# A change to a kernel

A Trainium2 kernel in raw Bass. Each change is traced through the code before it is run; then its result is given, and at the end why.

## The inputs

From the reference program:

~~~python
D_MODEL = 1024
BATCH = 1
SEQ = 512
DEPTH = 2
N_MIXERS = 2
N_SSD_LAYERS = (DEPTH + 1) // 2
N_DSA_LAYERS = DEPTH // 2
EPS = 1e-6
SSD_EXPAND = 2
SSD_D_INNER = SSD_EXPAND * D_MODEL
SSD_HEAD_DIM = 64
SSD_HEADS = SSD_D_INNER // SSD_HEAD_DIM
SSD_GROUPS = 8
SSD_HEADS_PER_GROUP = SSD_HEADS // SSD_GROUPS
SSD_STATE = 128
SSD_CONV = 4
SSD_CHUNK = 128
SSD_GN = SSD_GROUPS * SSD_STATE
SSD_CONV_DIM = SSD_D_INNER + 2 * SSD_GN
SSD_PROJ = SSD_D_INNER + SSD_CONV_DIM + SSD_HEADS
ATT_HEADS = 16
ATT_KV_HEADS = 4
ATT_Q_PER_KV = ATT_HEADS // ATT_KV_HEADS
ATT_HEAD_DIM = 64
IDX_HEADS = 8
IDX_HEAD_DIM = 64
TOPK_MAX = 256
Q_BLOCK = 128
DSA_Q_END = ATT_HEADS * ATT_HEAD_DIM
DSA_K_END = DSA_Q_END + ATT_KV_HEADS * ATT_HEAD_DIM
DSA_V_END = DSA_K_END + ATT_KV_HEADS * ATT_HEAD_DIM
DSA_QI_END = DSA_V_END + IDX_HEADS * IDX_HEAD_DIM
DSA_KI_END = DSA_QI_END + IDX_HEAD_DIM
DSA_PROJ = DSA_KI_END + IDX_HEADS
MOE_GROUPS = 4
MOE_EXPERTS_PER_GROUP = 4
MOE_TOPK = 2
~~~

The reference program's inputs, by name, type and shape:

~~~text
x: float32 [1, 512, 1024]
c: float32 [1, 1024]
ada_w: float32 [2, 1024, 6144]
ada_b: float32 [2, 6144]
norm_mix: float32 [2, 1024]
norm_ffn: float32 [2, 1024]
ssd_w_in: float32 [1, 1024, 6176]
ssd_conv_w: float32 [1, 4, 4096]
ssd_conv_b: float32 [1, 4096]
ssd_dt_bias: float32 [1, 32]
ssd_a_log: float32 [1, 32]
ssd_d: float32 [1, 32]
ssd_norm: float32 [1, 2048]
ssd_w_out: float32 [1, 2048, 1024]
dsa_w_in: float32 [1, 1024, 2120]
dsa_q_norm: float32 [1, 64]
dsa_k_norm: float32 [1, 64]
dsa_w_out: float32 [1, 1024, 1024]
moe_w_group: float32 [2, 1024, 4]
moe_b_group: float32 [2, 4]
moe_w_expert: float32 [2, 1024, 16]
moe_b_expert: float32 [2, 16]
moe_w1: float32 [2, 16, 1024, 256]
moe_w3: float32 [2, 16, 1024, 256]
moe_w2: float32 [2, 16, 256, 1024]
~~~

## The kernel

This version passes the check below. Parts that the changes do not touch are left out, as marked.

~~~python
from contextlib import ExitStack
import numpy as np
import concourse.bass as bass
from concourse import mybir
F32 = mybir.dt.float32
I32 = mybir.dt.int32
ALU = mybir.AluOpType
ACT = mybir.ActivationFunctionType
AX = mybir.AxisListType
P = 128
D = 1024
SEQ = 512
NT = SEQ // P
KD = D // P
EPS = 1e-6
NEG = -1e30
TAKEN = -3e38
DI = 2048
G = 8
HEADS = 32
HD = 64
NS = 128
GC = DI // G
JH = HEADS // G
OFF_Z, OFF_X, OFF_B, OFF_C, OFF_DT = 0, DI, 2 * DI, 2 * DI + G * NS, 2 * DI + 2 * G * NS
CT = DI // P
CONV_TILES = (DI + 2 * G * NS) // P
GW = 2 * GC + 2 * NS
LOG1P_TERMS = 8
QH, KVH = 16, 4
IH = 8
TOPK = min(256, SEQ // 4)
QK_HEADS = QH + KVH
OFF_Q, OFF_K, OFF_V = 0, 1024, 1280
OFF_QI, OFF_KI, OFF_WI = 1536, 2048, 2112
NG, EG = 4, 4
NE = NG * EG
FH = 256
HALF = P // 2
NP = NE // 2
OVER = 2 * SEQ // (HALF + 1)
NB = NP + OVER
OVER_AT = tuple(range(HALF, SEQ, P))
ADA_SLOT = KD * D
EXPERT_SLOT = KD * 2 * FH + 2 * D
PER_USE = {
# ... lines 47 to 49 left out
    "pe_idx": 1, "d_idx": 1, "over_ids": 1,
    **{f"exp13_{s}": 32 * (NP // 2 + (OVER + 3 - s) // 4) for s in range(4)},
    **{f"exp2_{s}": 16 * (NP // 2 + (OVER + 3 - s) // 4) for s in range(4)},
    "y_stored_0": 16 * ((NB + 1) // 2), "y_stored_1": 16 * (NB // 2),
    "pe_t": 2 * NB, "t_ev0": NB, "t_ev1": NB, "pe_h": NB, "a_mt": NB, "d_hid": NB, "pe_ht": NB, "a_ht": NB, "pe_o": NB,
    "d_yo": NB, "yg_0": 32, "yg_1": 32, "yg_2": 32, "yg_3": 32,
}
CREDIT = ("pe_df", "pe_st", "pe_yt", "d_bt", "a_ex", "a_yn", "a_ye", "d_skip", "d_cb", "d_w", "d_y", "d_st", "d_mu",
          "d_ad", "p_y")
def build(nc, t):
    with ExitStack() as ctx:
        def sb(name, shape, dt=F32):
            return ctx.enter_context(nc.sbuf_tensor(name, shape, dt))
        sems = {}
        def sem(name):
            name = name.split(".")[0]
            if name not in sems:
                sems[name] = ctx.enter_context(nc.semaphore(name))
            return sems[name]
        def count(name, value):
            base, _, use = name.partition(".")
            if use:
                value = value + (int(use) - (base == "x_up")) * PER_USE[base]
            return value + (base in CREDIT)
        def due(value):
            return not isinstance(value, int) or value > 0
        def chunks_before(u):
            tt, kv = max(u, 0) // 4, max(u, 0) % 4
            return 4 * (tt * (tt + 1) // 2) + kv * (tt + 1)
        def credit(eng, names):
            for name in names:
                eng.sem_inc(sem(name), 1)
        bank = [ctx.enter_context(nc.psum_tensor(f"bank{i}", [P, 512], F32)) for i in range(8)]
        xn_dram = [nc.dram_tensor(f"xn_rows{l}", (SEQ, D), F32, kind="Internal").ap() for l in range(2)]
        y_dram = nc.dram_tensor("slot_rows", ((NB + 1) * P, D), F32, kind="Internal").ap()
# ... lines 85 to 89 left out
        after = sb("after", [P, P])
        before = sb("before", [P, P])
        causal = sb("causal", [P, P])
        ones = sb("ones", [P, P])
        iota = sb("iota", [P, P])
        iota_b = sb("iota_b", [P, NB])
        row64 = sb("row64", [P, NE])
        over_base = sb("over_base", [P, NE])
# ... lines 98 to 111 left out
            def __init__(self):
                self.at = 0
            def __call__(self, *shape, dt=F32):
                n = int(np.prod(shape))
                v = work[:, self.at:self.at + n]
                self.at += n
                assert self.at <= 18944, self.at
                if dt is not F32:
                    v = v.bitcast(dt)
                if len(shape) == 2:
                    v = v.rearrange("p (a b) -> p a b", b=shape[1])
                if len(shape) == 3:
                    v = v.rearrange("p (a b c) -> p a b c", b=shape[1], c=shape[2])
                return v
        xn_flat = xn[:].rearrange("p t d -> p (t d)")
        slot = [wts[:, i * EXPERT_SLOT:(i + 1) * EXPERT_SLOT] for i in range(4)]
        ada_buf = wts[:, 2 * EXPERT_SLOT:2 * EXPERT_SLOT + ADA_SLOT]
        hT_flat = wts[:, 2 * EXPERT_SLOT + ADA_SLOT:]
# ... lines 130 to 167 left out
        M = mv(2, NT, NE)
# ... lines 169 to 175 left out
        R = mv(8, P)
        Bm = mv(8, NB)
        idx = mv(NB, dt=I32)
        ovt = mv(OVER, NE)
        ovf = mv(OVER)
# ... lines 181 to 183 left out
        V = av(NT, KVH * HD)
# ... lines 185 to 189 left out
        PT = av(4, 4 * P)
# ... lines 191 to 203 left out
        sqs = xn_flat[:, 0:QK_HEADS * HD]
        w13 = [s[:, 0:KD * 2 * FH].rearrange("p (w k f) -> p w k f", w=2, k=KD) for s in slot]
        w2s = [s[:, KD * 2 * FH:].rearrange("p (k n) -> p k n", k=2) for s in slot]
        gw = [s.rearrange("p (k f) -> p k f", k=KD) for s in slot[0:2]]
        wo_ssd = [hT_flat[:, i * 2048:(i + 1) * 2048].rearrange("p (c n) -> p c n", c=2) for i in range(2)]
        ada = [ada_buf.rearrange("p (k n) -> p k n", k=KD), yT.rearrange("p c t -> p (c t)").rearrange("p (k n) -> p k n", k=KD)]
        late_sum = [zs[1].rearrange("p a b -> p (a b)"), work[:, upad_at:upad_at + D]]
        wq = [ada_buf[:, i * 4096:(i + 1) * 4096].rearrange("p (k f) -> p k f", k=KD) for i in range(2)]
        wkv = wts[:, 0:4096].rearrange("p (k f) -> p k f", k=KD)
        wqi = wts[:, 4096:8192].rearrange("p (k f) -> p k f", k=KD)
        wo_dsa = ada_buf.rearrange("p (c n) -> p c n", c=KD)
        w_in = t["ssd_w_in"][0].rearrange("(p k) n -> p k n", k=KD)
        ada_d = t["ada_w"].rearrange("l (p k) (j n) -> l j p k n", k=KD, j=6)
        dsa_in = t["dsa_w_in"][0].rearrange("(p k) n -> p k n", k=KD)
        def bc(ap, n):
            return ap.unsqueeze(2).broadcast_to([ap.shape[0], ap.shape[1], n])
        def rep(ap, n):
            return ap.unsqueeze(1).broadcast_to([ap.shape[0], n, ap.shape[1]])
        def row_bc(ap, n):
            return ap.rearrange("(o n) -> o n", o=1).broadcast_to([P, n])
        def overflow(eng, l):
            eng.wait_ge(sem(f"over_ids.{l}"), count(f"over_ids.{l}", 1))
            return eng.value_load(ovi[0:1, OVER:OVER + 1], min_val=0, max_val=OVER)
        def filled(eng, filling, ob):
            return eng.If(ob < filling)
        def top_up(eng, filling, per_block):
            for ob in range(OVER):
                with eng.If(filling < ob + 1):
                    for name, n in per_block:
                        eng.sem_inc(sem(name.format(par=ob % 2, slot=ob % 4)), n)
        block = ctx.enter_context(nc.Block())
        @block.sync
        def _(sp):
            def load_ada(i, buf, s):
                sp.dma_start(buf, ada_d[i // 6, i % 6]).then_inc(s, 16)
            def load_group(g, par):
                s = sem(f"group_w{par}")
                for dst, col, n in ((0, OFF_X, GC), (GC, OFF_B, NS), (GC + NS, OFF_C, NS), (GC + 2 * NS, OFF_Z, GC)):
                    sp.dma_start(gw[par][:, :, dst:dst + n], w_in[:, :, bass.DynSlice(g * n + col, n)]).then_inc(s, 16)
# ... lines 243 to 250 left out
            def ssd_loads(g, par, last):
                if not last:
                    sp.wait_ge(sem("pe_z"), g * NT + NT)
                    load_group(g + 2, par)
                sp.wait_ge(sem("pe_ad"), g + 1)
                load_ada(g + 3, ada[0], sem("ada_in"))
            def load_wo(n):
                sp.dma_start(wo_ssd[n % 2], t["ssd_w_out"][0, n * 256:(n + 1) * 256, :].rearrange("(c p) n -> p c n", p=P)
                             ).then_inc(sem(f"wo_in{n % 2}"), 16)
            def load_expert(l, e, s):
                for i, w in enumerate(("moe_w1", "moe_w3")):
                    src = t[w][l].rearrange("e (p k) f -> e p k f", k=KD)[bass.DynSlice(e, 1)].rearrange("o p k f -> (o p) k f")
                    sp.dma_start(w13[s][:, i], src).then_inc(sem(f"exp13_{s}.{l}"), 16)
            def load_w2(l, e, s):
                src = t["moe_w2"][l].rearrange("e (p k) n -> e p k n", k=2)[bass.DynSlice(e, 1)].rearrange("o p k n -> (o p) k n")
                sp.dma_start(w2s[s], src).then_inc(sem(f"exp2_{s}.{l}"), 16)
            for g in range(G):
                if g == G - 1:
                    sp.wait_ge(sem("pe_z"), NT * G)
                    for n in range(2):
                        load_wo(n)
                    for e in range(2):
                        load_expert(0, e, e)
                        load_w2(0, e, e)
                ssd_loads(g, g % 2, g >= G - 2)
                if g == 0:
                    for n in range(0, (OVER + 1) * P, SEQ):
                        rows = min(SEQ, (OVER + 1) * P - n)
                        sp.dma_start(y_dram[NP * P + n:NP * P + n + rows, :], t["x"][0, 0:rows, :]).then_inc(sem("rows_set"), 16)
            sp.wait_ge(sem("pe_wo"), 1)
            load_wo(2)
            sp.wait_ge(sem("d_late"), 1)
            load_ada(11, ada[0], sem("ada_in"))
            for n in range(3, 8):
                sp.wait_ge(sem("pe_wo"), n - 1)
                load_wo(n)
                if n == 5:
                    sp.wait_ge(sem("d_late"), 2)
                    load_expert(0, 2, 2)
                    load_w2(0, 2, 2)
            def moe_loads(l):
                sp.wait_ge(sem(f"pe_rt.{l}"), count(f"pe_rt.{l}", 1))
                load_expert(l, 3, 3)
                load_w2(l, 3, 3)
                with sp.Fori(0, NP // 2 - 1) as i:
                    for par in range(2):
                        sp.wait_ge(sem(f"pe_h.{l}"), count(f"pe_h.{l}", i * 2 + par + 1))
                        for side in range(2):
                            load_expert(l, i * 4 + 2 * par + side + 4, 2 * par + side)
                        sp.wait_ge(sem(f"pe_o.{l}"), count(f"pe_o.{l}", i * 2 + par + 1))
                        for side in range(2):
                            load_w2(l, i * 4 + 2 * par + side + 4, 2 * par + side)
                filling = overflow(sp, l)
                with sp.Fori(0, (OVER + 3) // 4) as i:
                    for q in range(4):
                        ob = i * 4 + q
                        with filled(sp, filling, ob):
                            e = sp.value_load(ovi[0:1, bass.DynSlice(ob, 1)], min_val=0, max_val=NE - 1)
                            freed = ob + NP - (1, 2, 2, 3)[q]
                            sp.wait_ge(sem(f"pe_h.{l}"), count(f"pe_h.{l}", freed))
                            load_expert(l, e, q)
                            sp.wait_ge(sem(f"pe_o.{l}"), count(f"pe_o.{l}", freed))
                            load_w2(l, e, q)
                return filling
            filling = moe_loads(0)
            sp.wait_ge(sem("x_up.2"), count("x_up.2", NT))
            top_up(sp, filling, (("exp13_{slot}", 32), ("exp2_{slot}", 16)))
            sp.dma_start(wqi, dsa_in[:, :, OFF_QI:OFF_QI + 512]).then_inc(sem("wqi_in"), 16)
            for i in range(2):
                sp.dma_start(kiw[:, :, i * HD:(i + 1) * HD], dsa_in[:, :, OFF_KI:OFF_KI + HD]).then_inc(sem("wqi_in"), 16)
                sp.dma_start(qkw[i * HD:(i + 1) * HD, 0:1], t["dsa_q_norm"].rearrange("o (d a) -> d (o a)", a=1)).then_inc(sem("wqi_in"), 16)
                sp.dma_start(qkw[i * HD:(i + 1) * HD, 1:2], t["dsa_k_norm"].rearrange("o (d a) -> d (o a)", a=1)).then_inc(sem("wqi_in"), 16)
            sp.dma_start(wiw, dsa_in[:, :, OFF_WI:OFF_WI + IH]).then_inc(sem("wqi_in"), 16)
            for i in range(2):
                sp.dma_start(wq[i], dsa_in[:, :, OFF_Q + i * 512:OFF_Q + (i + 1) * 512]).then_inc(sem("wq_in"), 16)
            sp.dma_start(wkv, dsa_in[:, :, OFF_K:OFF_K + 512]).then_inc(sem("wkv_in"), 16)
            sp.wait_ge(sem("pe_qkv"), NT)
            sp.dma_start(wo_dsa, t["dsa_w_out"][0].rearrange("(c p) n -> p c n", p=P)).then_inc(sem("wo_dsa_in"), 16)
            for e in range(2):
                load_expert(1, e, e)
                load_w2(1, e, e)
            sp.wait_ge(sem("pe_xo"), 2 * NT)
            load_expert(1, 2, 2)
            load_w2(1, 2, 2)
            moe_loads(1)
            for i in range(NT):
                sp.wait_ge(sem("x_up.4"), count("x_up.4", i + 1))
                sp.dma_start(t["out"][0, i * P:(i + 1) * P, :], x[:, i, :]).then_inc(sem("out_stored"), 16)
            sp.wait_ge(sem("out_stored"), 16 * NT)
        @block.gpsimd
        def _(pool):
            credit(pool, [n for n in CREDIT if n[0] == "p" and n[1] == "_"])
            def mask(tile, inside, fill, op, step):
                pool.memset(tile[:], inside)
                pool.drain()
                pool.affine_select(out=tile[:], in_=tile[:], compare_op=op, fill=fill, base=0,
                                   pattern=[[-step, P]], channel_multiplier=step)
            mask(ident, 0.0, 1.0, ALU.not_equal, 1)
            mask(upto, 1.0, 0.0, ALU.is_ge, -1)
            mask(after, 1.0, 0.0, ALU.is_gt, 1)
            mask(before, 1.0, 0.0, ALU.is_gt, -1)
            mask(causal, 0.0, NEG, ALU.is_ge, 1)
            pool.memset(ones[:], 1.0)
            pool.iota(iota[:], pattern=[[1, P]], base=0, channel_multiplier=0, allow_small_or_imprecise_dtypes=True)
            pool.iota(iota_b[:], pattern=[[P, NB]], base=0, channel_multiplier=0, allow_small_or_imprecise_dtypes=True)
            pool.iota(row64[:], pattern=[[HALF, NE]], base=0, channel_multiplier=0, allow_small_or_imprecise_dtypes=True)
            pool.iota(over_base[:], pattern=[[-HALF, NE]], base=NP * P - HALF, channel_multiplier=0, allow_small_or_imprecise_dtypes=True)
            pool.iota(tokid[:], pattern=[[P, NT]], base=0, channel_multiplier=1, allow_small_or_imprecise_dtypes=True)
            pool.iota(pref[:], pattern=[[0, NT], [-1, 4]], base=4, channel_multiplier=0, allow_small_or_imprecise_dtypes=True)
            pool.memset(expo[:], -0.5)
            pool.memset(epst[:], EPS)
            for i in range(2):
                pool.memset(upad[i][:, 0:3], 0.0)
            pool.drain().then_inc(sem("consts"), 1)
            def norm(i):
                pool.wait_ge(sem(f"n_sq.{i}"), count(f"n_sq.{i}", NT))
                pool.tensor_scalar(rstd[:, i], ssq[:, i], 1.0 / D, EPS, ALU.mult, ALU.add)
                pool.drain()
                pool.tensor_tensor(rstd[:, i], rstd[:, i], expo[:, 0:NT], ALU.pow).then_inc(sem(f"n_rs.{i}"), 1)
            norm(0)
            def params(gn, par):
                pool.tensor_copy(gp[par][:, 0:2, :], cwT[:, :, bass.DynSlice(gn * 2, 2)].rearrange("p a c -> p c a"))
                pool.tensor_copy(gp[par][:, 2:3, :], cwT[:, :, bass.DynSlice(gn + CT, 1)].rearrange("p a c -> p c a"))
                pool.tensor_copy(gp[par][:, 3:4, :], cwT[:, :, bass.DynSlice(gn + CT + G, 1)].rearrange("p a c -> p c a"))
                pool.tensor_copy(gn_w[par], nwT[:, bass.DynSlice(gn * 2, 2)])
                pool.drain().then_inc(sem("p_gp"), 1)
            def triangle(g, j, m):
                if due(m - 1):
                    pool.wait_ge(sem("pe_df"), count("pe_df", m - 1))
                pool.tensor_tensor(tria[j % 2], rep(upto[:], JH), bc(aa[:, j, bass.DynSlice(g * JH, JH)], P),
                                   ALU.mult).then_inc(sem("p_tri"), 1)
# ... lines 382 to 407 left out
            def group(g, par, last):
                if not last:
                    if due(g * NT):
                        pool.wait_ge(sem("a_ye"), count("a_ye", g * NT))
                    if due(g * NT):
                        pool.wait_ge(sem("d_mu"), count("d_mu", g * NT))
                    params(g + 1, 1 - par)
                for j in range(NT):
                    step(g, j, par, last)
# ... lines 417 to 421 left out
            def moe(l):
                norm(1 + 2 * l)
                pool.wait_ge(sem(f"xn_stored.{l}"), count(f"xn_stored.{l}", 16))
                pool.wait_ge(sem(f"d_idx.{l}"), count(f"d_idx.{l}", 1))
                filling = overflow(pool, l)
                def gather(b):
                    if due(2 * (b - 1)):
                        pool.wait_ge(sem(f"pe_t.{l}"), count(f"pe_t.{l}", 2 * (b - 1)))
                    pool.indirect_dma_start(xg[b % 2], None, xn_dram[l],
                                            bass.IndirectOffsetOnAxis(ap=idx[:, b:b + 1], axis=0)).then_inc(sem(f"gath{l}_{b % 2}"), 16)
                for b in range(NP):
                    gather(b)
                for b in range(NP, NB):
                    with pool.If(filling > b - NP):
                        gather(b)
                for i in range(2):
                    pool.wait_ge(sem(f"y_stored_{i}.{l}"), count(f"y_stored_{i}.{l}", 16 * (NP // 2)))
                for b in range(NP, NB):
                    with pool.If(filling > b - NP):
                        pool.wait_ge(sem(f"y_stored_{b % 2}.{l}"), count(f"y_stored_{b % 2}.{l}", 16 * (b // 2 + 1)))
                for tt in range(NT):
                    for c in range(2):
                        pool.indirect_dma_start(yg[tt][c], None, y_dram,
                                                bass.IndirectOffsetOnAxis(ap=sloti[:, c, tt:tt + 1], axis=0)
                                                ).then_inc(sem(f"yg_{tt}.{l}"), 16)
                return filling
# ... lines 448 to 456 left out
        def _(pe):
            credit(pe, [n for n in CREDIT if n[:2] == "pe"])
            def mm(out, lhsT, rhs, k, n):
                return pe.matmul(out, lhsT, rhs, start=(k == 0), stop=(k == n - 1))
            def ada_columns(rows, at=0):
                for k in range(KD):
                    last = pe.matmul(bank[7][:, GC + at + k:GC + at + k + 1], rows[:, k:D:KD], ones[:, 0:1], start=True, stop=True)
                return last
            def norm(i):
                pe.wait_ge(sem(f"n_xn.{i}"), count(f"n_xn.{i}", NT))
                for k in range(KD):
                    if k >= 2:
                        pe.wait_ge(sem(f"n_ev{k % 2}.{i}"), count(f"n_ev{k % 2}.{i}", k // 2))
                    for tt in range(NT):
                        last = pe.transpose(bank[k % 2][:, tt * P:(tt + 1) * P], xn[:, tt, k:D:KD], ident[:])
                    last.then_inc(sem(f"n_tr.{i}"), 1)
            def hT_ready(i):
                pe.wait_ge(sem(f"n_ev0.{i}"), count(f"n_ev0.{i}", KD // 2))
                pe.wait_ge(sem(f"n_ev1.{i}"), count(f"n_ev1.{i}", KD // 2))
            def gate(i, banks):
                for k in range(KD):
                    last = pe.matmul(bank[banks[k // 4]][:, (k % 4) * P:(k % 4 + 1) * P],
                                     modcol[:, 3 * i + 2, k:k + 1].broadcast_to([P, P]), ident[:], start=True, stop=True)
                    if k % 4 == 3:
                        last.then_inc(sem(f"pe_gate.{i}"), 1)
# ... lines 482 to 497 left out
            def project_x(gn, par, j):
                n = gn * NT + j
                if due(n - 1):
                    pe.wait_ge(sem("a_xe"), n - 1)
                for k in range(KD):
                    last = mm(bank[j % 2][:], gw[par][:, k, j * P:(j + 1) * P], hT[:, k, :], k, KD)
                last.then_inc(sem("pe_x"), 1)
            def project_z(gn, par, j):
                n = gn * NT + j
                if due(n):
                    pe.wait_ge(sem("d_zs"), n)
                for k in range(KD):
                    last = mm(bank[2][:, 0:GC], hT[:, k, j * P:(j + 1) * P],
                              gw[par][:, k, 2 * GC:], k, KD)
                last.then_inc(sem("pe_z"), 1)
# ... lines 513 to 557 left out
            def turn_y(g, j):
                m = g * NT + j
                pe.wait_ge(sem("a_yn"), count("a_yn", m + 1))
                pe.wait_ge(sem("a_ex"), count("a_ex", m + (2 if j < NT - 1 else 1)))
                for i in range(2):
                    last = pe.transpose(bank[4][:, i * P:(i + 1) * P], yn[:, i * P:(i + 1) * P], ident[:])
                last.then_inc(sem("pe_yt"), 1)
# ... lines 565 to 604 left out
            def project(c, tt):
                for hh in range(2):
                    last = mm(bank[2 * tt + hh][:], yT[:, c, tt * P:(tt + 1) * P],
                              wo_ssd[(c // 2) % 2][:, c % 2, hh * 512:(hh + 1) * 512], c, CT)
                return last
# ... lines 610 to 621 left out
            def moe(l):
# ... lines 623 to 636 left out
                for n in range(8):
                    last = mm(bank[6][:, 0:NB], R[:, n, :], Bm[:, n, :], n, 8)
                last.then_inc(sem(f"pe_idx.{l}"), 1)
                def turn_rows(b, par, n):
                    pe.wait_ge(sem(f"gath{l}_{par}"), count(f"gath{l}_{par}", n * 16 + 16))
                    for hh in range(2):
                        if due(b):
                            pe.wait_ge(sem(f"t_ev{hh}.{l}"), count(f"t_ev{hh}.{l}", b))
                        for k in range(4):
                            kk_ = hh * 4 + k
                            last = pe.transpose(bank[hh][:, k * P:(k + 1) * P], xg[par][:, kk_:D:KD], ident[:])
                        last.then_inc(sem(f"pe_t.{l}"), 1)
                def rows_ready(b):
                    pe.wait_ge(sem(f"t_ev0.{l}"), count(f"t_ev0.{l}", b + 1))
                    pe.wait_ge(sem(f"t_ev1.{l}"), count(f"t_ev1.{l}", b + 1))
                    if due(b - 1):
                        pe.wait_ge(sem(f"d_hid.{l}"), count(f"d_hid.{l}", b - 1))
                def up_pair(b, par, n):
                    rows_ready(b)
                    for side in range(2):
                        pe.wait_ge(sem(f"exp13_{2 * par + side}.{l}"), count(f"exp13_{2 * par + side}.{l}", n * 32 + 32))
                    for k in range(KD):
                        for side in range(2):
                            half = slice(side * HALF, (side + 1) * HALF)
                            last = mm(bank[2 + par][half, :], xgT[par][:, k, half], w13[2 * par + side][:, :, k, :], k, KD)
                    last.then_inc(sem(f"pe_h.{l}"), 1)
                def up_over(b, par, s, n):
                    rows_ready(b)
                    pe.wait_ge(sem(f"exp13_{s}.{l}"), count(f"exp13_{s}.{l}", n * 32 + 32))
                    for k in range(KD):
                        last = mm(bank[2 + par][:], xgT[par][:, k, :], w13[s][:, :, k, :], k, KD)
                    last.then_inc(sem(f"pe_h.{l}"), 1)
                def turn_hidden(b, par):
                    pe.wait_ge(sem(f"d_hid.{l}"), count(f"d_hid.{l}", b + 1))
                    if due(b):
                        pe.wait_ge(sem(f"a_ht.{l}"), count(f"a_ht.{l}", b))
                    for k in range(2):
                        last = pe.transpose(bank[4][:, k * P:(k + 1) * P], hid[:, k:FH:2], ident[:])
                    last.then_inc(sem(f"pe_ht.{l}"), 1)
                def hidden_ready(b):
                    pe.wait_ge(sem(f"a_ht.{l}"), count(f"a_ht.{l}", b + 1))
                    if due(b):
                        pe.wait_ge(sem(f"d_yo.{l}"), count(f"d_yo.{l}", b))
                def down_pair(b, par, n):
                    hidden_ready(b)
                    for side in range(2):
                        pe.wait_ge(sem(f"exp2_{2 * par + side}.{l}"), count(f"exp2_{2 * par + side}.{l}", n * 16 + 16))
                    for hh in range(2):
                        for k in range(2):
                            for side in range(2):
                                half = slice(side * HALF, (side + 1) * HALF)
                                last = mm(bank[6 + hh][half, :], hidT[:, k, half],
                                          w2s[2 * par + side][:, k, hh * 512:(hh + 1) * 512], k, 2)
                    last.then_inc(sem(f"pe_o.{l}"), 1)
                def down_over(b, s, n):
                    hidden_ready(b)
                    pe.wait_ge(sem(f"exp2_{s}.{l}"), count(f"exp2_{s}.{l}", n * 16 + 16))
                    for hh in range(2):
                        for k in range(2):
                            last = mm(bank[6 + hh][:], hidT[:, k, :], w2s[s][:, k, hh * 512:(hh + 1) * 512], k, 2)
                    last.then_inc(sem(f"pe_o.{l}"), 1)
                pe.wait_ge(sem(f"d_idx.{l}"), count(f"d_idx.{l}", 1))
                turn_rows(0, 0, 0)
                up_pair(0, 0, 0)
                turn_rows(1, 1, 0)
                up_pair(1, 1, 0)
                turn_hidden(0, 0)
                turn_rows(2, 0, 1)
                down_pair(0, 0, 0)
                def pair(i, turn_last):
                    for par in range(2):
                        b, n = i * 2 + par, i + par
                        up_pair(b, par, i)
                        turn_hidden(b - 1, 1 - par)
                        if par == 0 or turn_last:
                            turn_rows(b + 1, 1 - par, n)
                        down_pair(b - 1, 1 - par, n - 1)
                with pe.Fori(1, NP // 2 - 1) as i:
                    pair(i, True)
                pair(NP // 2 - 1, False)
                filling = overflow(pe, l)
                with filled(pe, filling, 0):
                    turn_rows(NP, 0, NP // 2)
                    up_over(NP, 0, 0, NP // 2)
                turn_hidden(NP - 1, 1)
                with filled(pe, filling, 1):
                    turn_rows(NP + 1, 1, NP // 2)
                down_pair(NP - 1, 1, NP // 2 - 1)
                with pe.Fori(0, (OVER + 3) // 4) as i:
                    for q in range(4):
                        ob = i * 4 + q
                        b, par, ahead = ob + NP, q % 2, (q + 1) // 4
                        with filled(pe, filling, ob + 1):
                            up_over(b + 1, 1 - par, (q + 1) % 4, i + NP // 2 + ahead)
                        with filled(pe, filling, ob):
                            turn_hidden(b, par)
                        with filled(pe, filling, ob + 2):
                            turn_rows(b + 2, par, i * 2 + (q + 2) // 2 + NP // 2)
                        with filled(pe, filling, ob):
                            down_over(b, q, i + NP // 2)
                return filling
            pe.wait_ge(sem("x_up.1"), count("x_up.1", NT))
            pe.wait_ge(sem("d_late"), 2)
            ada_columns(late_sum[0])
            ada_columns(late_sum[1], KD).then_inc(sem("pe_ada"), 1)
            filling = moe(0)
            gate(2, (2, 3))
            norm(2)
            top_up(pe, filling, (("pe_t", 2), ("pe_h", 1), ("pe_ht", 1), ("pe_o", 1)))
            hT_ready(2)
            pe.wait_ge(sem("wqi_in"), 16 * 8)
            pe.wait_ge(sem("d_gate.2"), count("d_gate.2", 2))
            for j in range(5):
                if due(j - 1):
                    pe.wait_ge(sem("a_qi"), j - 1)
                for k in range(KD):
                    lw = wqi[:, k, j * P:(j + 1) * P] if j < 4 else kiw[:, k, :]
                    last = mm(bank[j % 2][:], lw, hT[:, k, :], k, KD)
                last.then_inc(sem("pe_qi"), 1)
            for tt in range(NT):
                for k in range(KD):
                    last = mm(bank[2][:, tt * IH:(tt + 1) * IH], hT[:, k, tt * P:(tt + 1) * P], wiw[:, k], k, KD)
            last.then_inc(sem("pe_wi"), 1)
            pe.wait_ge(sem("a_qi"), 5)
            def index(tt):
                w = (tt + 1) * P
                if tt > 2:
                    pe.wait_ge(sem("qk_ev"), 3 * (tt - 2))
                for h in range(IH):
                    n = (tt - 1) * IH + h
                    if due(n - 1):
                        pe.wait_ge(sem("a_rel"), n - 1)
                    rows = slice((h % 2) * HD, (h % 2 + 1) * HD)
                    pe.matmul(bank[6 + n % 2][:, 0:w], qiT[rows, h // 2, tt * P:(tt + 1) * P], kiT[rows, 0:w],
                              start=True, stop=True).then_inc(sem("pe_is"), 1)
            index(1)
            pe.wait_ge(sem("wq_in"), 32)
            pe.wait_ge(sem("wkv_in"), 16)
            pe.wait_ge(sem("d_wi"), 1)
            def turn_qk(tt):
                pe.wait_ge(sem("d_qkn"), tt + 1)
                pe.wait_ge(sem("a_rel"), IH * min(tt + 2, NT - 1))
                for gi in range(3):
                    n = 3 * tt + gi
                    if due(n - 1):
                        pe.wait_ge(sem("qk_ev"), n - 1)
                    for i in range(4):
                        src = qkn[:, (gi * 4 + i) * P:(gi * 4 + i + 1) * P]
                        last = pe.transpose(bank[6 + n % 2][:, i * P:(i + 1) * P], src, ident[:])
                    last.then_inc(sem("pe_qk"), 1)
            for tt in range(NT):
                b0 = 3 * (tt % 2)
                if due(tt - 1):
                    pe.wait_ge(sem("d_qkn"), tt - 1)
                if due(tt - 1):
                    pe.wait_ge(sem("a_v"), tt - 1)
                for i in range(3):
                    for k in range(KD):
                        last = mm(bank[b0 + i][:], hT[:, k, tt * P:(tt + 1) * P], (wq[0], wq[1], wkv)[i][:, k, :], k, KD)
                last.then_inc(sem("pe_qkv"), 1)
                if tt == 0:
# ... lines 798 to 804 left out
            def scores(u):
                tt, kv = u // 4, u % 4
                w = (tt + 1) * P
                for i in range(4):
                    h = 4 * kv + i
                    rows = slice((h % 2) * HD, (h % 2 + 1) * HD)
                    if u > 0:
                        pe.wait_ge(sem("d_sm"), 4 * (u - 1) + i + 1)
                    pe.matmul(bank[i][:, 0:w], qT[rows, h // 2, tt * P:(tt + 1) * P], kT[rows, kv, 0:w],
                              start=True, stop=True).then_inc(sem("pe_s"), 1)
# ... lines 815 to 860 left out
        def _(act):
            credit(act, [n for n in CREDIT if n[0] == "a"])
            def copy(out, in_):
                return act.activation(out, in_, ACT.Copy)
            def squares(i):
                for tt in range(NT):
                    if i > 0:
                        act.wait_ge(sem("x_up"), (i - 1) * NT + tt + 1)
                    act.activation(xn[:, tt], x[:, tt], ACT.Square, accum_out=ssq[:, i, tt:tt + 1]).then_inc(sem(f"n_sq.{i}"), 1)
            def norm(i):
                act.wait_ge(sem(f"n_col.{i}"), count(f"n_col.{i}", 1))
                for k in range(1, KD, 2):
                    act.wait_ge(sem(f"n_tr.{i}"), count(f"n_tr.{i}", k + 1))
                    act.activation(hT[:, k, :], bank[1][:], ACT.Identity, bias=modcol[:, 3 * i, k:k + 1],
                                   scale=acol[:, i, k:k + 1]).then_inc(sem(f"n_ev1.{i}"), 1)
# ... lines 876 to 895 left out
            def conv_in(gn, par, j):
                n = gn * NT + j
                if j == 0:
                    act.wait_ge(sem("p_gp"), gn + 1)
                act.wait_ge(sem("pe_x"), n + 1)
                if due(n - 1):
                    act.wait_ge(sem("d_mu"), count("d_mu", n - 1))
                copy(upad[j % 2][:, 3:515], bank[j % 2][:])
                act.activation(cacc[j % 2], bank[j % 2][:], ACT.Identity, bias=gp[par][:, j, 4:5],
                               scale=gp[par][:, j, 3:4]).then_inc(sem("a_xe"), 1)
            def conv_tanh(gn, j):
                n = gn * NT + j
                act.wait_ge(sem("d_cv"), n + 1)
                act.activation(th[j % 2], cacc[j % 2], ACT.Tanh).then_inc(sem("a_th"), 1)
            def z_tanh(gn, j):
                n = gn * NT + j
                act.wait_ge(sem("pe_z"), n + 1)
                if due(n):
                    act.wait_ge(sem("d_zs"), n)
                act.activation(zt, bank[2][:, 0:GC], ACT.Tanh, scale=0.5).then_inc(sem("a_zt"), 1)
# ... lines 916 to 951 left out
            def y_out(g, par, j):
                act.wait_ge(sem("pe_yt"), count("pe_yt", g * NT + j + 1))
                for i in range(2):
                    act.activation(yT[:, bass.DynSlice(g * 2 + i, 1), j * P:(j + 1) * P],
                                   bank[4][:, i * P:(i + 1) * P].unsqueeze(1), ACT.Copy, scale=gn_w[par][:, i:i + 1])
                act.drain().then_inc(sem("a_ye"), 1)
# ... lines 958 to 962 left out
            def moe(l):
# ... lines 964 to 979 left out
                def turned(b, par):
                    act.wait_ge(sem(f"pe_t.{l}"), count(f"pe_t.{l}", b * 2 + 2))
                    if due(b - 1):
                        act.wait_ge(sem(f"pe_h.{l}"), count(f"pe_h.{l}", b - 1))
                    for k in range(4):
                        act.activation(xgT[par][:, 4 + k, :], bank[1][:, k * P:(k + 1) * P], ACT.Identity,
                                       bias=modcol[:, 3 * i, 4 + k:5 + k], scale=acol[:, i, 4 + k:5 + k])
                    act.drain().then_inc(sem(f"t_ev1.{l}"), 1)
                def gate_tanh(b, par):
                    act.wait_ge(sem(f"pe_h.{l}"), count(f"pe_h.{l}", b + 1))
                    if due(b):
                        act.wait_ge(sem(f"d_hid.{l}"), count(f"d_hid.{l}", b))
                    act.activation(mth, bank[2 + par][:, 0:FH], ACT.Tanh, scale=0.5).then_inc(sem(f"a_mt.{l}"), 1)
                def hidden_turned(b):
                    act.wait_ge(sem(f"pe_ht.{l}"), count(f"pe_ht.{l}", b + 1))
                    if due(b):
                        act.wait_ge(sem(f"pe_o.{l}"), count(f"pe_o.{l}", b))
                    copy(hidT.rearrange("p a b -> p (a b)"), bank[4][:, 0:2 * P]).then_inc(sem(f"a_ht.{l}"), 1)
                def result(b, par):
                    act.wait_ge(sem(f"d_yo.{l}"), count(f"d_yo.{l}", b + 1))
                    act.dma_start(y_dram.rearrange("(b p) d -> b p d", p=P)[bass.DynSlice(b, 1)].rearrange("o p d -> (o p) d"),
                                  yo[par]).then_inc(sem(f"y_stored_{par}.{l}"), 16)
# ... lines 1002 to 1009 left out
                def pair(i, turn_last):
                    for par in range(2):
                        b = i * 2 + par
                        gate_tanh(b, par)
                        hidden_turned(b - 1)
                        if par == 0 or turn_last:
                            turned(b + 1, 1 - par)
                        result(b - 1, 1 - par)
# ... lines 1018 to 1042 left out
            squares(2)
            top_up(act, filling, (("t_ev1", 1), ("a_mt", 1), ("a_ht", 1), ("y_stored_{par}", 16)))
            norm(2)
            for j in range(5):
                act.wait_ge(sem("pe_qi"), j + 1)
                copy(qiT[:, j, :] if j < 4 else kiT, bank[j % 2][:]).then_inc(sem("a_qi"), 1)
            def rectify(tt):
                w = (tt + 1) * P
                for h in range(IH):
                    n = (tt - 1) * IH + h
                    act.wait_ge(sem("pe_is"), n + 1)
                    if due(n - 1):
                        act.wait_ge(sem("d_acc"), n - 1)
                    act.activation(rel[n % 2][:, 0:w], bank[6 + n % 2][:, 0:w], ACT.Relu, scale=HD ** -0.5).then_inc(sem("a_rel"), 1)
            def turned_qk(tt):
                for gi in (0, 1, 2):
                    n = 3 * tt + gi
                    act.wait_ge(sem("pe_qk"), n + 1)
                    dst = qT[:, 4 * gi:4 * gi + 4, tt * P:(tt + 1) * P] if gi < 2 else kT[:, :, tt * P:(tt + 1) * P]
                    act.activation(dst, bank[6 + n % 2][:].rearrange("p (a b) -> p a b", b=P), ACT.Copy,
                                   scale=qkw[:, gi // 2:gi // 2 + 1]).then_inc(sem("qk_ev"), 1)
# ... lines 1064 to 1101 left out
        def _(dve):
            credit(dve, [n for n in CREDIT if n[0] == "d"])
            def tt_(out, a, b, op):
                dve.tensor_tensor(out, a, b, op)
                dve.drain()
            def ts_(out, a, s1_, s2_, op0, op1=ALU.bypass):
                if s2_ is None:
                    dve.tensor_scalar(out, a, s1_, None, op0)
                else:
                    dve.tensor_scalar(out, a, s1_, s2_, op0, op1)
                dve.drain()
            def stt(out, a, s, b, op0, op1):
                return dve.scalar_tensor_tensor(out=out, in0=a, scalar=s, in1=b, op0=op0, op1=op1)
            def red(out, a, op):
                dve.tensor_reduce(out, a, AX.X, op)
                dve.drain()
            def ada_sum(buf, chunks, out=None):
                for k in chunks:
                    if k == 0:
                        ins = dve.tensor_scalar(buf[:, 0], buf[:, 0], cond[:, 0:1], None, ALU.mult)
                    else:
                        ins = stt(out if k == KD - 1 and out is not None else buf[:, 0], buf[:, k], cond[:, k:k + 1],
                                  buf[:, 0], ALU.mult, ALU.add)
                    if k < KD - 1:
                        dve.drain()
                return ins
            def ada_out(i, at=0):
                return dve.tensor_tensor(modcol[:, i, :], bank[7][:, GC + at:GC + at + KD], adab[:, i, :], ALU.add)
            def norm(i):
                dve.wait_ge(sem(f"n_rs.{i}"), count(f"n_rs.{i}", 1))
                for tt in range(NT):
                    dve.tensor_scalar(xn[:, tt], x[:, tt], rstd[:, i, tt:tt + 1], None, ALU.mult).then_inc(sem(f"n_xn.{i}"), 1)
                if i == 0:
                    first_pieces()
                dve.drain()
                stt(acol[:, i], modcol[:, 3 * i + 1], 1.0, normw[:, i], ALU.add, ALU.mult).then_inc(sem(f"n_col.{i}"), 1)
                dve.drain()
                for k in range(0, KD, 2):
                    dve.wait_ge(sem(f"n_tr.{i}"), count(f"n_tr.{i}", k + 1))
                    dve.tensor_scalar(hT[:, k, :], bank[0][:], acol[:, i, k:k + 1], modcol[:, 3 * i, k:k + 1],
                                      ALU.mult, ALU.add).then_inc(sem(f"n_ev0.{i}"), 1)
            def gate(i, banks, dst):
                for hh in range(2):
                    dve.wait_ge(sem(f"pe_gate.{i}"), count(f"pe_gate.{i}", hh + 1))
                    dve.tensor_copy(dst.rearrange("p (q k) -> p k q", k=KD)[:, 4 * hh:4 * hh + 4, :],
                                    bank[banks[hh]][:].rearrange("p (k q) -> p k q", k=4)).then_inc(sem(f"d_gate.{i}"), 1)
            def first_pieces():
                for n in range(2):
                    for q in range(4):
                        dve.wait_ge(sem(f"ada_first{n}{q}"), 16)
                        ins = ada_sum(ada[n], range(2 * q, 2 * q + 2))
                    ins.then_inc(sem("d_first"), 1)
                dve.wait_ge(sem("par_in"), 160)
                for n in range(2):
                    dve.wait_ge(sem("pe_ada"), n + 1)
                    ada_out(n).then_inc(sem("d_ada"), 1)
# ... lines 1158 to 1195 left out
            def conv(gn, par, j):
                n = gn * NT + j
                dve.wait_ge(sem("a_xe"), n + 1)
                for k in range(3):
                    ins = stt(cacc[j % 2], upad[j % 2][:, k:k + SEQ], gp[par][:, j, k:k + 1], cacc[j % 2], ALU.mult, ALU.add)
                    if k < 2:
                        dve.drain()
                ins.then_inc(sem("d_cv"), 1)
            def conv_silu(gn, par, j):
                n = gn * NT + j
                dve.wait_ge(sem("a_th"), n + 1)
                stt(xbcT[par][:, j, :], th[j % 2], 1.0, cacc[j % 2], ALU.add, ALU.mult).then_inc(sem("d_mu"), 1)
            def z_silu(gn, par, j):
                n = gn * NT + j
                dve.wait_ge(sem("a_zt"), n + 1)
                stt(zs[par][:, j], zt, 1.0, bank[2][:, 0:GC], ALU.add, ALU.mult).then_inc(sem("d_zs"), 1)
# ... lines 1212 to 1215 left out
            def heads(ap):
                return ap.rearrange("p (h d) -> p h d", d=HD)
# ... lines 1218 to 1284 left out
            def onehot(dst, vals, mx):
                red(mx, vals, ALU.max)
                tt_(cand, vals, bc(mx, 4), ALU.is_equal)
                tt_(cand, cand, pref[:], ALU.mult)
                red(g3, cand, ALU.max)
                tt_(dst, cand, bc(g3, 4), ALU.is_equal)
            def moe(l):
# ... lines 1292 to 1350 left out
                def each(ap, n):
                    return ap.rearrange("p c t -> p (c t)").unsqueeze(2).broadcast_to([P, 2 * NT, n])
                dve.tensor_tensor(R, rep(iota[:], 2 * NT), each(rowf, P), ALU.is_equal)
                tt_(Bm, rep(iota_b[:], 2 * NT), each(blk, NB), ALU.is_equal)
                dve.tensor_tensor(Bm.rearrange("p (c t) n -> p c t n", c=2), Bm.rearrange("p (c t) n -> p c t n", c=2),
                                  tokid[:].unsqueeze(1).unsqueeze(3).broadcast_to([P, 2, NT, NB]), ALU.mult)
                dve.drain().then_inc(sem(f"d_r.{l}"), 1)
                dve.wait_ge(sem(f"pe_idx.{l}"), count(f"pe_idx.{l}", 1))
                dve.tensor_copy(idx, bank[6][:, 0:NB]).then_inc(sem(f"d_idx.{l}"), 1)
                tt_(ovt[0:1], rep(cumi[0:1, :], OVER), bc(iota[0:1, 0:OVER], NE), ALU.is_le)
                red(ovf[0:1], ovt[0:1], ALU.add)
# ... lines 1362 to 1373 left out
                def turned(b, par):
                    dve.wait_ge(sem(f"pe_t.{l}"), count(f"pe_t.{l}", b * 2 + 1))
                    if due(b - 1):
                        dve.wait_ge(sem(f"pe_h.{l}"), count(f"pe_h.{l}", b - 1))
                    for k in range(4):
                        dve.tensor_scalar(xgT[par][:, k, :], bank[0][:, k * P:(k + 1) * P], acol[:, i, k:k + 1],
                                          modcol[:, 3 * i, k:k + 1], ALU.mult, ALU.add)
                    dve.drain().then_inc(sem(f"t_ev0.{l}"), 1)
                def hidden(b, par):
                    dve.wait_ge(sem(f"a_mt.{l}"), count(f"a_mt.{l}", b + 1))
                    stt(mh1, mth, 1.0, bank[2 + par][:, 0:FH], ALU.add, ALU.mult)
                    dve.drain()
                    if due(b):
                        dve.wait_ge(sem(f"pe_ht.{l}"), count(f"pe_ht.{l}", b))
                    dve.tensor_tensor(hid, mh1, bank[2 + par][:, FH:2 * FH], ALU.mult).then_inc(sem(f"d_hid.{l}"), 1)
                def result(b, par, n):
                    dve.wait_ge(sem(f"pe_o.{l}"), count(f"pe_o.{l}", b + 1))
                    if due(n * 16):
                        dve.wait_ge(sem(f"y_stored_{par}.{l}"), count(f"y_stored_{par}.{l}", n * 16))
                    dve.tensor_tensor(yo[par][:, 0:512], bank[6][:], gatebc[:, 0:512], ALU.mult)
                    dve.tensor_tensor(yo[par][:, 512:], bank[7][:], gatebc[:, 512:], ALU.mult)
                    dve.drain().then_inc(sem(f"d_yo.{l}"), 1)
                turned(0, 0)
                hidden(0, 0)
                turned(1, 1)
                hidden(1, 1)
                turned(2, 0)
                result(0, 0, 0)
                def pair(i, turn_last):
                    for par in range(2):
                        b, n = i * 2 + par, i + par
                        hidden(b, par)
                        if par == 0 or turn_last:
                            turned(b + 1, 1 - par)
                        result(b - 1, 1 - par, n - 1)
                with dve.Fori(1, NP // 2 - 1) as ii:
                    pair(ii, True)
                pair(NP // 2 - 1, False)
                filling = overflow(dve, l)
                with filled(dve, filling, 0):
                    turned(NP, 0)
                    hidden(NP, 0)
                with filled(dve, filling, 1):
                    turned(NP + 1, 1)
                result(NP - 1, 1, NP // 2 - 1)
                with dve.Fori(0, (OVER + 1) // 2) as ii:
                    for par in range(2):
                        ob = ii * 2 + par
                        b, n = ob + NP, ii + NP // 2
                        with filled(dve, filling, ob + 1):
                            hidden(b + 1, 1 - par)
                        with filled(dve, filling, ob + 2):
                            turned(b + 2, par)
                        with filled(dve, filling, ob):
                            result(b, par, n)
                if l == 0:
                    gate(2, (2, 3), gatebc1)
                for tt in range(NT):
                    dve.wait_ge(sem(f"yg_{tt}.{l}"), count(f"yg_{tt}.{l}", 32))
                    stt(x[:, tt], yg[tt][0], wc1[:, tt:tt + 1], x[:, tt], ALU.mult, ALU.add)
                    dve.drain()
                    stt(x[:, tt], yg[tt][1], wc2[:, tt:tt + 1], x[:, tt], ALU.mult, ALU.add
                        ).then_inc(sem(f"x_up.{2 + 2 * l}"), 1)
                return filling
            filling = moe(0)
            norm(2)
            top_up(dve, filling, (("t_ev0", 1), ("d_hid", 1), ("d_yo", 1)))
            dve.wait_ge(sem("pe_wi"), 1)
            dve.tensor_scalar(wi.rearrange("p t h -> p (t h)"), bank[2][:, 0:NT * IH], IH ** -0.5, None, ALU.mult).then_inc(sem("d_wi"), 1)
            dve.tensor_copy(sel[:, 0, 0:P], causal[:])
            dve.drain()
            def index(tt):
                w = (tt + 1) * P
                s = sel[:, tt, 0:w]
                n = (tt - 1) * IH
                for h in range(IH):
                    dve.wait_ge(sem("a_rel"), n + h + 1)
                    if h == 0:
                        dve.tensor_scalar(s, rel[(n + h) % 2][:, 0:w], wi[:, tt, 0:1], None, ALU.mult).then_inc(sem("d_acc"), 1)
                    else:
                        stt(s, rel[(n + h) % 2][:, 0:w], wi[:, tt, h:h + 1], s, ALU.mult, ALU.add).then_inc(sem("d_acc"), 1)
                    dve.drain()
            def choose(tt):
                w = (tt + 1) * P
                s = sel[:, tt, 0:w]
                tt_(sel[:, tt, tt * P:w], sel[:, tt, tt * P:w], causal[:], ALU.add)
                for _ in range(TOPK // 8):
                    dve.max(out=max8, in_=s)
                    dve.drain()
                    dve.match_replace(out=s, in_to_replace=max8, in_values=s, imm_value=TAKEN)
                    dve.drain()
                dve.tensor_scalar(s, s, TAKEN * 0.5, NEG, ALU.is_gt, ALU.mult)
                dve.drain()
            index(1)
            choose(1)
            for tt in range(NT):
                b0 = 3 * (tt % 2)
                dve.wait_ge(sem("a_sqs"), tt + 1)
                dve.tensor_reduce(hss, sqs.rearrange("p (h d) -> p h d", d=HD), AX.X, ALU.add).then_inc(sem("d_hss"), 1)
                dve.wait_ge(sem("p_hrs"), tt + 1)
                if due(3 * tt):
                    dve.wait_ge(sem("pe_qk"), 3 * tt)
# ... lines 1476 to 1500 left out
            def turned_out(u):
                base = chunks_before(u)
                for c in range(u // 4 + 1):
                    if (base + c) % 2 == 1:
                        dve.wait_ge(sem("pe_pt"), base + c + 1)
                        if due(u):
                            dve.wait_ge(sem("pe_pv"), u)
                        dve.tensor_copy(PT[:, c, :], bank[5][:]).then_inc(sem("d_pt"), 1)
# ... lines 1509 to 1532 left out
INPUTS = ["x", "c", "ada_w", "ada_b", "norm_mix", "norm_ffn", "ssd_w_in", "ssd_conv_w", "ssd_conv_b", "ssd_dt_bias",
          "ssd_a_log", "ssd_d", "ssd_norm", "ssd_w_out", "dsa_w_in", "dsa_q_norm", "dsa_k_norm", "dsa_w_out",
          "moe_w_group", "moe_b_group", "moe_w_expert", "moe_b_expert", "moe_w1", "moe_w3", "moe_w2"]
def kernel(**inputs):
# ... lines 1537 to 1540 left out
    for name in INPUTS:
        a = np.ascontiguousarray(inputs[name])
        arrays["in_" + name] = a
        tensors[name] = nc.dram_tensor("in_" + name, a.shape, mybir.dt.from_np(a.dtype), kind="ExternalInput").ap()
    tensors["out"] = nc.dram_tensor("out", (1, SEQ, D), F32, kind="ExternalOutput").ap()
# ... lines 1546 to 1549 left out
~~~

## The check

Each version is built for the chip and then run in the instruction-level simulator with its race detector on. The run must end, and the outputs must be finite and agree with the reference within bounds. A version can fail by a data race, a semaphore race, a deadlock, NaN or inf, wrong values, a read of memory that it has not written, or a refusal by the build. The simulator fills memory that was never written with NaN and refuses most reads of bytes that still belong to an earlier tile.

## Change 1, to the kernel above

~~~diff
--- before.py
+++ after.py
@@ -313,17 +313,18 @@
                             load_w2(l, e, q)
                 return filling
             filling = moe_loads(0)
+            sp.wait_ge(sem("pe_o.0"), count("pe_o.0", NB))
+            sp.dma_start(wqi, dsa_in[:, :, OFF_QI:OFF_QI + 512]).then_inc(sem("wqi_in"), 16)
+            for i in range(2):
+                sp.dma_start(wq[i], dsa_in[:, :, OFF_Q + i * 512:OFF_Q + (i + 1) * 512]).then_inc(sem("wq_in"), 16)
+            sp.dma_start(wkv, dsa_in[:, :, OFF_K:OFF_K + 512]).then_inc(sem("wkv_in"), 16)
+            top_up(sp, filling, (("exp13_{slot}", 32), ("exp2_{slot}", 16)))
             sp.wait_ge(sem("x_up.2"), count("x_up.2", NT))
-            top_up(sp, filling, (("exp13_{slot}", 32), ("exp2_{slot}", 16)))
-            sp.dma_start(wqi, dsa_in[:, :, OFF_QI:OFF_QI + 512]).then_inc(sem("wqi_in"), 16)
             for i in range(2):
                 sp.dma_start(kiw[:, :, i * HD:(i + 1) * HD], dsa_in[:, :, OFF_KI:OFF_KI + HD]).then_inc(sem("wqi_in"), 16)
                 sp.dma_start(qkw[i * HD:(i + 1) * HD, 0:1], t["dsa_q_norm"].rearrange("o (d a) -> d (o a)", a=1)).then_inc(sem("wqi_in"), 16)
                 sp.dma_start(qkw[i * HD:(i + 1) * HD, 1:2], t["dsa_k_norm"].rearrange("o (d a) -> d (o a)", a=1)).then_inc(sem("wqi_in"), 16)
             sp.dma_start(wiw, dsa_in[:, :, OFF_WI:OFF_WI + IH]).then_inc(sem("wqi_in"), 16)
-            for i in range(2):
-                sp.dma_start(wq[i], dsa_in[:, :, OFF_Q + i * 512:OFF_Q + (i + 1) * 512]).then_inc(sem("wq_in"), 16)
-            sp.dma_start(wkv, dsa_in[:, :, OFF_K:OFF_K + 512]).then_inc(sem("wkv_in"), 16)
             sp.wait_ge(sem("pe_qkv"), NT)
             sp.dma_start(wo_dsa, t["dsa_w_out"][0].rearrange("(c p) n -> p c n", p=P)).then_inc(sem("wo_dsa_in"), 16)
             for e in range(2):
@@ -740,9 +741,9 @@
             ada_columns(late_sum[0])
             ada_columns(late_sum[1], KD).then_inc(sem("pe_ada"), 1)
             filling = moe(0)
+            top_up(pe, filling, (("pe_t", 2), ("pe_h", 1), ("pe_ht", 1), ("pe_o", 1)))
             gate(2, (2, 3))
             norm(2)
-            top_up(pe, filling, (("pe_t", 2), ("pe_h", 1), ("pe_ht", 1), ("pe_o", 1)))
             hT_ready(2)
             pe.wait_ge(sem("wqi_in"), 16 * 8)
             pe.wait_ge(sem("d_gate.2"), count("d_gate.2", 2))
~~~

### Trace

1. Hunks in order.
 - SP: a new wait `pe_o.0` >= `count("pe_o.0", NB)`. The loads of `wqi`, `wq[0..1]` and `wkv` move ahead of the `x_up.2` wait, and so does `top_up` on `exp13_*` and `exp2_*`. `kiw`, `qkw` and `wiw` stay behind `x_up.2`.
 - PE: `top_up` on `pe_t`, `pe_h`, `pe_ht`, `pe_o` moves ahead of `gate(2, (2, 3))` and `norm(2)`.

2. Constants. OVER = 1024 // 65 = 15, NP = 8, NB = 23. `pe_o` is not in CREDIT and its use is 0, so the new wait is for 23. With f filled overflow blocks, the matmuls give 8 + f and `top_up` gives 15 - f, so the total is 23.

3. Can the SP wait hang? PE reaches `top_up` after `moe(0)`, whose expert loads SP issues before the new wait. Nothing printed in PE's `moe(0)` tail needs `wqi` or `x_up.2`. With the old PE order it would still be reachable, only later. No cycle is visible; part of `moe` is left out.

4. Do the early loads overwrite live weights? EXPERT_SLOT = 4096 + 2048 = 6144 words. `wkv` is 0:4096 (slot 0). `wqi` is 4096:8192 (slots 0 and 1). `wq` lies in `ada_buf`, 12288:20480 (slots 2 and 3). `hT_flat` starts at 20480 and is not touched. The readers of the slots are PE matmuls. Value 23 is reached only when all 8 + f matmul increments and all added ones have landed, whatever their order, so the slot reads have finished. The expert DMAs landed before PE passed its `exp13`/`exp2` waits. On the visible views this closes. The placement of `yg`, `xg` and `yo` is left out and is not guessed.

5. Counts on the moved loads. `wqi_in`: 1 + 2*3 + 1 = 8 DMAs, and PE waits for 128, the full sum. `wq_in` is 32 and `wkv_in` is 16, as PE expects. A full sum is safe in any completion order.

6. SP's `top_up` on `exp13_{slot}` and `exp2_{slot}`: are any waits on those still pending? The only printed waiters are PE's `up_*` and `down_*`, all passed once `pe_o` is 23. Layer 1 uses offset counts, and its loads are issued after `pe_qkv`. Closed by `sp.wait_ge(sem("pe_o.0"), ...)`.

7. PE's `top_up`: which consumers are still behind when it runs? Before the change it followed `norm(2)`, whose `n_xn.2` wait follows DVE's whole `moe(0)`; every layer 0 waiter had passed. Now it follows the last `down_over` (or `down_pair(7, ...)` if f = 0) with no wait between.
 - `pe_ht`, `pe_h`: the last `hidden_ready(b)` waited for `a_ht` >= b + 1, so ACT and DVE had passed their waits for block b.
 - `pe_t`: `t_ev0`/`t_ev1` were waited on, and every gather of a filled block had landed. Closed as well.
 - `pe_o`: DVE's `result(b, par, n)` for the last block waits for `pe_o` >= b + 1 = 8 + f. Nothing on PE waits for that result before `top_up`.

8. The `pe_o` case with f = 5. The last block is b = 12 and DVE waits for 13. Twelve increments have landed. The 13th is on the final matmul, `last.then_inc(sem(f"pe_o.{l}"), 1)`, after eight products of 128 partitions by 512 columns over two halves and k. Reduced correctly: `down_over` issues 2*2 = 4 matmuls; `down_pair` issues 8. Then, for ob = 5..14, `eng.sem_inc(sem(...), n)` adds 1 each to `pe_o`.

9. Is a `sem_inc` held behind the matmul? The Trainium skill's PSUM page says sequencer semaphore operations wait only for earlier instructions to be dispatched, not completed, so an increment there is no completion signal. Each block bumps `pe_t`, `pe_h`, `pe_ht`, then `pe_o`, and there is no `pe.drain()`. The first added `pe_o` increment can bring 12 to 13 while the last matmuls still write banks 6 and 7. DVE's wait for 13 can thus be met by either the matmul's increment or the added one. If it passes early, `dve.tensor_tensor(yo[par][:, 0:512], bank[6][:], ...)` and the bank 7 line meet a live PE write.

10. Does f remove it? Only f = 15 adds nothing; 1024 rows over 16 experts with 64 seats each is very unlikely to fill all 15. With f = 0 the same holds for `result(7, 1, 3)` and value 8.

11. Remaining: `gate(2, (2, 3))` writes banks 2 and 3 after the last `d_hid` wait, as before. `norm(2)` keeps its `n_xn.2` wait before banks 0 and 1.

12. Weighing: the SP side closes, by the exact total of 23. The open place is the moved PE `top_up`, whose bare increments share `pe_o` with a matmul still in flight and a DVE wait still pending. The forecast is a semaphore race there, with the bank 6/7 conflict as its consequence. The doubt is whether the check orders PE's `sem_inc` behind its matmuls; if it does, the version passes.

Verdict before the run: it fails with a semaphore race (chance of passing: 42 in 100).

### Result

The version failed with a semaphore race.

~~~text
SemaphoreRace: PE (I-3666) increments semaphore 130:pe_o from 13 to 14 and is not ordered after DVE (I-9869)'s wait for it >= 13, which can be met by PE (I-3358) (incremented it to 13) and also by this update: on hardware the wait may pass after either.
~~~

## Trying a fix

Step 9 found this fault: PE's I-3666 is an early `top_up` increment of `pe_o`, 13 to 14; DVE's I-9869 is the last `result` wait for 13; I-3358 raises it to 13. PE must wait for `d_yo` of every filled block first.

~~~diff
--- before.py
+++ after.py
@@ -742,4 +742,8 @@
             ada_columns(late_sum[1], KD).then_inc(sem("pe_ada"), 1)
             filling = moe(0)
+            pe.wait_ge(sem("d_yo.0"), count("d_yo.0", NP))
+            for ob in range(OVER):
+                with filled(pe, filling, ob):
+                    pe.wait_ge(sem("d_yo.0"), count("d_yo.0", NP + ob + 1))
             top_up(pe, filling, (("pe_t", 2), ("pe_h", 1), ("pe_ht", 1), ("pe_o", 1)))
             gate(2, (2, 3))
~~~

The last wait passes at 8 + f, after DVE's last `pe_o` wait and its reads of banks 6 and 7, so every added increment follows both. DVE adds to `d_yo` only after `norm(2)`, which needs later PE transposes, so no unfilled block is awaited and no cycle appears. SP still sees 23. The doubt left is an overlap or waiter in the unprinted lines behind SP's early loads. Chance of passing: 87 in 100.

The patched version passed the check.

The run confirms that ordering PE's added increments behind DVE's last result removes the race, in the simulator; the patched version was not run on a chip. SP's early loads stay. "PE must wait for `d_yo`" was too strict: by the rule below, PE could instead wait until the matmuls' own increments have brought `pe_o` to 8 + f. That form was not run. The wait on `d_yo` cures the fault, but also holds `gate(2, (2, 3))` until that result, which the gate does not need; the gate could stand before it. The case f = 0 likely went untested.

## Why change 1 failed

The rule behind the message: an increment that a wait for at least a count did not count is safe when it is ordered after the wait, or after the increments that the wait counted. The added step of `pe_o` had neither order.

In the passing kernel `norm(2)` stood between. Its `n_xn.2` wait is met only by DVE's `norm(2)`, which comes after all of DVE's `moe(0)`.

A chip could be harmed (not run). The Trainium skill's PSUM page says a sequencer semaphore operation waits only for dispatch of earlier engine work, so DVE could read banks 6 and 7 while the last matmuls still write them: stale sums or `PSUM_COLLISION`.

The trace in hindsight. The forecast was right, for the right cause. Steps 8 and 9 decided it: value 13, ten added increments, and a DVE wait still pending. One slip: step 8 says the last increment comes "after eight products"; `down_over` issues 2 × 2 = 4, which the same step then states. The other numbers recount correctly: 23, 128, 6144, and `result(7, 1, 3)` waiting for 8. Step 8's five filled blocks were an assumption, which fits the message's 13. Step 12's closing doubt asked the right question: an order behind the matmul's own increment would have made the added ones safe, and the check does not grant it to a bare `sem_inc`. Steps 3 and 4 rested partly on left-out lines; the patched version keeps SP's early loads, so the simulator accepts them.

To carry over. When bare increments that top up a semaphore are moved earlier, list every wait on it in other engines that does not count them and find the line proving that the last one has passed, or that the increments it counts have landed; the total being right is not enough, and having issued the matmuls orders nothing for the consumer.
